# A change to a kernel

A Trainium2 kernel in Tile. Each change is traced through the code before it is run; then its result is given, and at the end why.

## The inputs

From the reference program:

~~~python
D_MODEL = 1024
BATCH = 1
SEQ = 512
DEPTH = 2
GRID_W = 64
CTX_LEN = 256
CONV_WIDTH = 512
CONV_K = 31
N_HEADS = 8
QK_DIM = 64
V_DIM = 2 * QK_DIM
ATTN_WIDTH = N_HEADS * V_DIM
QK_COLS = N_HEADS * 2 * QK_DIM
D_FF = 4 * D_MODEL
ROPE_BASE = 10000.0
N_FREQ_AXIS = QK_DIM // 4
Q_BLOCK = 128
EPS = 1e-6
CONV_OFF = 0
Q_OFF = CONV_OFF + 2 * CONV_WIDTH
K_OFF = Q_OFF + QK_COLS
V_OFF = K_OFF + QK_COLS
GATE_OFF = V_OFF + ATTN_WIDTH
IN_COLS = GATE_OFF + 2 * D_MODEL
kernel_name = "hybrid_conformer_diffattn_dit_block"
_drawn_inputs = setup_inputs
def setup_inputs(seed: int = 0) -> dict:
    key = jax.random.key(seed)
    ks = jax.random.split(key, 26)
    f = jnp.float32
    nrm = lambda k, shape, s: (jax.random.normal(k, shape, f) * s).astype(f)
    return {
        "x": nrm(ks[0], (BATCH, SEQ, D_MODEL), 1.0),
        "c": nrm(ks[1], (BATCH, D_MODEL), 1.0),
        "ctx": nrm(ks[2], (BATCH, CTX_LEN, D_MODEL), 1.0),
        "c_ctx": nrm(ks[3], (D_MODEL,), 1.0),
        "w_ada": nrm(ks[4], (DEPTH, D_MODEL, 6 * D_MODEL), 0.5 * D_MODEL ** -0.5),
        "b_ada": nrm(ks[5], (DEPTH, 6 * D_MODEL), 0.02),
        "norm1_g": 1.0 + nrm(ks[6], (DEPTH, D_MODEL), 0.02),
        "w_in": nrm(ks[7], (DEPTH, D_MODEL, IN_COLS), D_MODEL ** -0.5),
        "b_gate": nrm(ks[8], (DEPTH, 2 * D_MODEL), 0.02),
        "q_norm_g": 1.0 + nrm(ks[9], (DEPTH, QK_DIM), 0.02),
        "k_norm_g": 1.0 + nrm(ks[10], (DEPTH, QK_DIM), 0.02),
        "lam_q": nrm(ks[11], (DEPTH, 2, QK_DIM), 0.1),
        "lam_k": nrm(ks[12], (DEPTH, 2, QK_DIM), 0.1),
        "attn_norm_g": 1.0 + nrm(ks[13], (DEPTH, V_DIM), 0.02),
        "w_dw": nrm(ks[14], (DEPTH, CONV_K, CONV_WIDTH), CONV_K ** -0.5),
        "b_dw": nrm(ks[15], (DEPTH, CONV_WIDTH), 0.02),
        "conv_ln_g": 1.0 + nrm(ks[16], (DEPTH, CONV_WIDTH), 0.02),
        "conv_ln_b": nrm(ks[17], (DEPTH, CONV_WIDTH), 0.02),
        "w_conv_out": nrm(ks[18], (DEPTH, CONV_WIDTH, D_MODEL), CONV_WIDTH ** -0.5),
        "w_attn_out": nrm(ks[19], (DEPTH, ATTN_WIDTH, D_MODEL), ATTN_WIDTH ** -0.5),
        "w_out": nrm(ks[20], (DEPTH, D_MODEL, D_MODEL), D_MODEL ** -0.5),
        "norm2_g": 1.0 + nrm(ks[21], (DEPTH, D_MODEL), 0.02),
        "w_mlp1": nrm(ks[22], (DEPTH, D_MODEL, D_FF), D_MODEL ** -0.5),
        "w_mlp2": nrm(ks[23], (DEPTH, D_FF, D_MODEL), D_FF ** -0.5),
    }
def setup_inputs(seed=0):
    import zlib
    import numpy as np
    out = dict(_drawn_inputs(seed))
    spreads = {}
    factors = {'norm1_g': 8.0,
     'b_gate': 8.0,
     'q_norm_g': 8.0,
     'k_norm_g': 8.0,
     'lam_q': 6.775,
     'lam_k': 5.47,
     'attn_norm_g': 8.0,
     'b_dw': 8.0,
     'conv_ln_g': 8.0,
     'conv_ln_b': 8.0,
     'norm2_g': 4.277}
    for name, (base, spread) in spreads.items():
        noise = np.random.default_rng([zlib.crc32(name.encode()), seed]).standard_normal(out[name].shape)
        drawn = base * np.exp(spread * noise) if base else spread * noise
        out[name] = __import__('jax').numpy.asarray(drawn.astype(out[name].dtype))
    for name, factor in factors.items():
        out[name] = (out[name] * factor).astype(out[name].dtype)
    return out
~~~

## The kernel

This version passes the check below. Parts that the changes do not touch are left out, as marked.

~~~python
import math
from contextlib import ExitStack
import concourse.bass as bass
import concourse.tile as tile
from concourse import mybir
from concourse._compat import with_exitstack
F32 = mybir.dt.float32
F32R = mybir.dt.float32r
AF = mybir.ActivationFunctionType
ALU = mybir.AluOpType
AX = mybir.AxisListType
P = 128
D = 1024
KT = D // P
SEQ = 512
CTX = 256
NT = SEQ + CTX
NTT = NT // P
DEPTH = 2
H = 8
QK = 64
CW = 512
CT = CW // P
TAPS = 31
PAD = TAPS // 2
FF = 4096
EPS = 1e-6
Q_OFF = 2 * CW
K_OFF = Q_OFF + D
V_OFF = K_OFF + D
G_OFF = V_OFF + D
ZW = PAD + SEQ + PAD + CTX + PAD
ZC = PAD + SEQ + PAD
C_ID, C_ONE, C_SGN, C_COS, C_SIN, C_END = 0, 128, 256, 384, 640, 896
R_BADA, R_N1, R_N2, R_BG, R_BDW, R_LNG, R_LNB, R_ANG, R_C, R_CC, R_END = (
    0, 48, 56, 64, 80, 84, 88, 92, 93, 101, 109)
LAT = slice(0, SEQ)
CTXS = slice(SEQ, NT)
def f32(ap):
    return ap.bitcast(F32)
# ... lines 41 to 47 left out
):
    nc = tc.nc
    PSUM = bass.MemoryType.PSUM
    DRAM = bass.MemoryType.DRAM
    cpool = ctx.enter_context(tc.tile_pool(name="cpool", bufs=1))
    lpool = ctx.enter_context(tc.tile_pool(name="lpool", bufs=2))
    wpool = ctx.enter_context(tc.tile_pool(name="wpool", bufs=2))
    hpool = ctx.enter_context(tc.tile_pool(name="hpool", bufs=1))
    spool = ctx.enter_context(tc.tile_pool(name="spool", bufs=2))
    dpool = ctx.enter_context(tc.tile_pool(name="dpool", bufs=1, space=DRAM))
    psA = ctx.enter_context(tc.tile_pool(name="psA", bufs=2, space=PSUM))
    def mm_tile(name):
        return psA.tile([P, 512], F32, tag="mm", name=name)
    def split(hi, lo, src, lo_eng=None):
        nc.scalar.activation(out=hi, in_=src, func=AF.Copy)
        (lo_eng or nc.vector).tensor_tensor(out=lo, in0=src, in1=f32(hi), op=ALU.subtract)
    def raw_slab(src, name):
        r = state["tp"].tile([P, KT, 256], F32, tag="raw", name=name, bufs=state["nraw"])
        nc.sync.dma_start(r, src)
        return r
    def load_slab(src, name, shape=(KT, 256), lo_eng=None):
        r = state["tp"].tile([P, *shape], F32, tag="raw", name=f"r_{name}", bufs=state["nraw"])
# ... lines 70 to 74 left out
        hi = wpool.tile([P, *shape], F32R, tag="whi", name=f"h_{name}")
        lo = wpool.tile([P, *shape], F32R, tag="wlo", name=f"l_{name}")
# ... lines 77 to 81 left out
    def rows(src, col0, ncols):
        return src[:, col0 : col0 + ncols].rearrange("(k p) n -> p k n", p=P)
    def mm3(ps, st, mv, first, last):
        (sh, sl), (mh, ml) = st, mv
        nc.tensor.matmul(ps, sh, mh, start=first, stop=False)
        nc.tensor.matmul(ps, sh, ml, start=False, stop=False)
        nc.tensor.matmul(ps, sl, mh, start=False, stop=last)
    def fm_block(ps, w, m0, a, toks, nk=KT, lo_last=False):
        if lo_last:
            for k in range(nk):
# ... lines 92 to 101 left out
    cst = cpool.tile([P, C_COS], F32, name="cst")
# ... lines 103 to 105 left out
    mhalf = cpool.tile([P, 8], F32, name="mhalf")
    nc.gpsimd.memset(mhalf, -0.5)
    xs_d = [dpool.tile([P, KT, NT], F32, name=f"xs_d{i}") for i in range(DEPTH)]
    at_d = [dpool.tile([H, P, NT], F32, name=f"at_d{i}") for i in range(DEPTH)]
    rs_d = [dpool.tile([H, SEQ if i == DEPTH - 1 else NT], F32, name=f"rs_d{i}")
# ... lines 111 to 113 left out
    first = {}
    def qk_slab(i, h, lo_eng=None):
        return load_slab([(slice(0, P), rows(w_in[i], Q_OFF + h * P, P)),
                          (slice(P, 256), rows(w_in[i], K_OFF + h * P, P))], f"wqk{i}_{h}",
                         lo_eng=lo_eng)
    def v_slab(i, pr, lo_eng=None):
        return load_slab(rows(w_in[i], V_OFF + 256 * pr, 256), f"wv{i}_{pr}", lo_eng=lo_eng)
    def layer_params(i):
        L = {}
        mi = state["mi"]
        sm = state["tp"].tile([P, 512], F32, tag="t2k", bufs=state["nt"], name=f"sm{i}")
# ... lines 125 to 129 left out
        both = lpool.tile([P, 2, P], F32, tag="cols", name=f"cols{i}")
# ... lines 131 to 133 left out
        tmp = state["tp"].tile([P, 512], F32, tag="t2k", bufs=state["nt"], name=f"lp{i}")
        gr = lpool.tile([P, 2, QK], F32, tag="gr", name=f"gr{i}", bufs=1)
# ... lines 136 to 138 left out
        cs = state["tp"].tile([P, 512], F32, tag="t2k", bufs=state["nt"], name=f"cs{i}")
# ... lines 140 to 142 left out
        tC = lpool.tile([P, 4, 2, QK], F32, tag="tC", name=f"tC{i}", bufs=1)
        tS = lpool.tile([P, 4, 2, QK], F32, tag="tS", name=f"tS{i}", bufs=1)
# ... lines 145 to 165 left out
        nlam = lpool.tile([P, 1], F32, tag="nlam", name=f"nlam{i}")
        nc.vector.tensor_scalar(nlam, ps[:, 0:1], -lam_init, None, ALU.add)
        L["nlam"] = nlam
        ag = lpool.tile([P, 1], F32, tag="ag", name=f"ag{i}")
        nc.vector.tensor_scalar(ag, cols[:, R_ANG : R_ANG + 1], 1.0 - lam_init, None, ALU.mult)
        L["ag"] = ag
        L["ad"] = lpool.tile([P, 2, 48], F32, tag="ad", name=f"ad{i}")
        L["A1"] = lpool.tile([P, 2, KT], F32, tag="A1", name=f"A1{i}")
        L["A2"] = lpool.tile([P, 2, KT], F32, tag="A2", name=f"A2{i}")
        return L
    def ada_slab(i, L, s):
        mi = state["mi"]
        r = raw_slab(rows(w_ada[i], 256 * s, 256), f"ada{i}_{s}")
        ps = mi(f"adaps{i}_{s}")
        for k in range(KT):
            j = k % 4
            nc.tensor.matmul(ps[32 * j : 32 * j + 32, :256], cvec[:, k, :], r[:, k, :],
                             start=k < 4, stop=k >= 4, tile_position=(0, 32 * j))
        if state["nt"] == 3:
            sb = state["tp"].tile([P, 512], F32, tag="t2k", bufs=3, name=f"adasb{i}_{s}")[:, :256]
        else:
            sb = spool.tile([P, 512], F32, tag="dg", name=f"adasb{i}_{s}", bufs=1)[:, :256]
        nc.scalar.activation(out=sb, in_=ps[:, :256], func=AF.Copy)
        pc = ps[:, 256:512]
        for m in range(2):
            nc.tensor.transpose(pc[:, m * P : m * P + P], sb[:, m * P : m * P + P], ident)
        ad = L["ad"][:, :, 2 * s : 2 * s + 2]
        for q in range(2):
            nc.vector.tensor_reduce(
                out=ad[:, q], in_=pc.rearrange("p (m j r) -> p m j r", m=2, j=4)[:, :, :, q],
                axis=AX.X, op=ALU.add)
        nc.vector.tensor_tensor(
            out=ad, in0=ad,
            in1=L["cols"][:, R_BADA + 2 * s : R_BADA + 2 * s + 2].unsqueeze(1)
            .to_broadcast([P, 2, 2]),
            op=ALU.add)
    def ada_gain(L, which, ks=slice(0, KT)):
        par, r0, nm = ((1, R_N1, "A1"), (4, R_N2, "A2"))[which]
        for s in range(2):
            nc.vector.scalar_tensor_tensor(
                out=L[nm][:, s, ks], in0=L["ad"][:, s, par * KT + ks.start : par * KT + ks.stop],
                scalar=1.0, in1=L["cols"][:, r0 + ks.start : r0 + ks.stop],
                op0=ALU.add, op1=ALU.mult)
    def rstd_bcast(colsum, n, scale, name):
        ms = spool.tile([P, 8], F32, tag="ms", name=f"ms_{name}")
        nc.vector.tensor_scalar(ms[:, :n], colsum, scale, EPS, ALU.mult, ALU.add)
        nc.gpsimd.tensor_tensor(out=ms[:, :n], in0=ms[:, :n], in1=mhalf[:, :n], op=ALU.pow)
        dg = spool.tile([P, 4, P], F32, tag="dg", name=f"dg_{name}", bufs=1)
        for t in range(n):
            nc.vector.tensor_scalar(dg[:, t, :], ident, ms[:, t : t + 1], None, ALU.mult)
        return dg
    def bcast(ps, dg, n):
        nc.tensor.matmul(ps[:, : n * P], ones, dg[:, :n, :].rearrange("p t d -> p (t d)"),
                         start=True, stop=True)
    def norm_mod(xt, acc, toks, s, A, sh, hh, hl, name):
        mi = state["mi"]
        n = (toks.stop - toks.start) // P
        W = n * P
        ps = mi(f"nc_{name}")
        for t in range(n):
            lo = toks.start + t * P
            nc.tensor.matmul(ps[:, t : t + 1], acc[:, lo : lo + P], ones[:, 0:1],
                             start=True, stop=True)
        dg = rstd_bcast(ps[:, :n], n, 1.0 / D, name)
        rb = mi(f"nb_{name}")
        bcast(rb, dg, n)
        for k in range(KT):
            u = state["xp"].tile([P, 512], F32, tag="u", bufs=3, name=f"nu_{name}_{k}")
            nc.vector.scalar_tensor_tensor(
                out=u[:, :W], in0=xt[:, k, toks], scalar=A[:, s, k : k + 1], in1=rb[:, :W],
                op0=ALU.mult, op1=ALU.mult)
            o = u[:, :W] if k % 2 else hh[:, k, toks]
            nc.scalar.activation(out=o, in_=u[:, :W], func=AF.Identity, bias=sh[:, s, k : k + 1])
            if k % 2:
                split(hh[:, k, toks], hl[:, k, toks], u[:, :W], nc.gpsimd)
            else:
                nc.vector.scalar_tensor_tensor(
                    out=hl[:, k, toks], in0=u[:, :W], scalar=sh[:, s, k : k + 1],
                    in1=f32(hh[:, k, toks]), op0=ALU.add, op1=ALU.subtract)
    def sumsq(acc, xt, k, toks, name):
        if k == 0:
            nc.scalar.activation(out=acc[:, toks], in_=xt[:, k, toks], func=AF.Square)
        else:
            sq = state["xp"].tile([P, 512], F32, tag="u", bufs=3, name=f"nsq_{name}_{k}")
            W = toks.stop - toks.start
            nc.scalar.activation(out=sq[:, :W], in_=xt[:, k, toks], func=AF.Square)
            nc.vector.tensor_tensor(out=acc[:, toks], in0=acc[:, toks], in1=sq[:, :W], op=ALU.add)
    xpool = tc.tile_pool(name="xpool0", bufs=1, side="right", reuse_waits="tile")
    xp = xpool.__enter__()
    mpool = tc.tile_pool(name="mi0", bufs=2, space=PSUM)
    mp = mpool.__enter__()
    state["mi"] = lambda name: mp.tile([P, 512], F32, tag="mi", name=name)
    state["tp"], state["nraw"], state["nt"] = xp, 4, 3
    XN = xp.tile([P, KT, NT], F32, tag="XN", name="XN0")
    X = xp.tile([P, KT, NT], F32, tag="X", name="X0")
    stp_ = tc.tile_pool(name="stage", bufs=4, reuse_waits="tile")
    stp = stp_.__enter__()
    xns = [stp.tile([P, D], F32, tag="xn", name=f"xn{t}", bufs=2) for t in range(NTT)]
    xrs = []
    for t in range(NTT):
        xr = stp.tile([P, D], F32, tag="xr", name=f"xr{t}", bufs=4)
# ... lines 267 to 269 left out
        if t == 1:
            L = layer_params(0)
    w_qk = qk_slab(0, 0, nc.gpsimd)
    def flip(dst, src, t, name):
        for h in range(2):
            ps = mm_tile(f"{name}_{h}")
            for k in range(4):
                nc.tensor.transpose(ps[:, k * P : k * P + P],
                                    src[:, (4 * h + k) * P : (4 * h + k + 1) * P], ident)
            o = dst[:, 4 * h : 4 * h + 4, t * P : t * P + P]
            i_ = ps.rearrange("p (k d) -> p k d", k=4)
            if h == 0:
                nc.scalar.activation(out=o, in_=i_, func=AF.Copy)
            else:
                nc.vector.tensor_copy(o, i_)
    rs = xp.tile([P, 8], F32, name="rs")
    for t in range(NTT):
        xn = xns[t]
        nc.scalar.activation(out=xn, in_=xrs[t], func=AF.Square, accum_out=rs[:, t : t + 1])
        r = rs[:, t : t + 1]
        nc.vector.tensor_scalar(r, r, 1.0 / D, EPS, ALU.mult, ALU.add)
        nc.gpsimd.tensor_tensor(out=r, in0=r, in1=mhalf[:, 0:1], op=ALU.pow)
        nc.vector.tensor_scalar(xn, xrs[t], r, None, ALU.mult)
        flip(X, xrs[t], t, f"xT{t}")
        flip(XN, xn, t, f"nT{t}")
    cvec = cpool.tile([P, KT, 32], F32, name="cvec")
    nc.gpsimd.memset(cvec, 0.0)
    sg = xp.tile([P, 16], F32, name="sg")
    nc.scalar.activation(out=sg, in_=L["cols"][:, R_C : R_C + 16], func=AF.Sigmoid)
    for s in range(2):
        nc.vector.tensor_tensor(
            out=cvec[:, :, s], in0=L["cols"][:, R_C + 8 * s : R_C + 8 * s + 8],
            in1=sg[:, 8 * s : 8 * s + 8], op=ALU.mult)
    hh = hpool.tile([P, KT, NT], F32R, tag="hh", name="h1h_0")
    hl = hpool.tile([P, KT, NT], F32R, tag="hl", name="h1l_0")
    ps_qk = [mm_tile(f"qk0_0_{t}") if t < 2 else
             mp.tile([P, 512], F32, tag="q0", name=f"qk0_0_{t}", bufs=4) for t in range(NTT)]
    def qk_part(k):
        for t in range(NTT):
            ts = slice(t * P, t * P + P)
            mm3(ps_qk[t][:, :256], (hh[:, k, ts], hl[:, k, ts]),
                (w_qk[0][:, k, :], w_qk[1][:, k, :]), k == 0, k == KT - 1)
    for q in range(4):
        ada_slab(0, L, 4 + q)
        ada_slab(0, L, q)
        ada_gain(L, 0, slice(2 * q, 2 * q + 2))
        for k in (2 * q, 2 * q + 1):
            for s, g in ((0, LAT), (1, CTXS)):
                nc.vector.tensor_scalar(XN[:, k, g], XN[:, k, g], L["A1"][:, s, k : k + 1],
                                        L["ad"][:, s, k : k + 1], ALU.mult, ALU.add)
                split(hh[:, k, g], hl[:, k, g], XN[:, k, g])
        if q:
            qk_part(2 * q - 2)
            qk_part(2 * q - 1)
    qk_part(KT - 2)
    qk_part(KT - 1)
    first["ps"], first["w"] = ps_qk, w_qk
    first["v"] = v_slab(0, 0, nc.gpsimd)
    with tc.issue_after(state["load"].ins):
        nc.sync.dma_start(xs_d[0], X)
    for pl in (stp_, xpool):
        pl.__exit__(None, None, None)
    early = (mpool,)
    def turn_tile(name):
        return mp.tile([P, 512], F32, tag="q0", name=name, bufs=4)
    for i in range(DEPTH):
        last = i == DEPTH - 1
        groups = [LAT] if last else [LAT, CTXS]
        halves = [slice(0, 256), slice(256, 512)] + ([] if last else [CTXS])
        qt_n = 4 if last else NTT
        nv = SEQ if last else NT
        cols = L["cols"]
        wi = w_in[i]
        qpool = tc.tile_pool(name=f"qpool{i}", bufs=2, side="right", reuse_waits="tile")
        qp = qpool.__enter__()
        apool = tc.tile_pool(name=f"apool{i}", bufs=2, reuse_waits="tile")
        ap = apool.__enter__()
        state["tp"], state["nraw"] = ap, 1
        def tp_tile(name):
            return pX.tile([P, 512], F32, tag="tp", name=name)
        def hst(k, t):
            s = slice(t * P, t * P + P)
            return hh[:, k, s], hl[:, k, s]
        zt = [None] * CT
        Z = None
        conv_w = {}
        CONV_NEXT = {("a", 0): ("a", 1), ("a", 1): ("g", 0), ("g", 0): ("g", 1)}
        def conv_load(part, s):
            return load_slab(rows(wi, (CW if part == "g" else 0) + 256 * s, 256), f"wc{part}{i}_{s}")
        def conv_a(s):
            nonlocal Z
            if Z is None:
                Z = qp.tile([P, CT, ZC if last else ZW], F32, tag="qk", name=f"z{i}")
                for z0 in (0, PAD + SEQ) if last else (0, PAD + SEQ, ZC + CTX):
                    nc.gpsimd.memset(Z[:, :, z0 : z0 + PAD], 0.0)
            w = conv_w.pop(("a", s), None) or conv_load("a", s)
            for m in range(2):
                cc = 2 * s + m
                z = zt[cc] = Z[:, cc]
                for g in groups:
                    W = g.stop - g.start
                    ps = mm_tile(f"ca{i}_{cc}_{g.start}")
                    fm_block(ps[:, :W], w, m * P, lambda k: (hh[:, k], hl[:, k]), g)
                    z0 = PAD if g is LAT else ZC
                    nc.scalar.activation(out=z[:, z0 : z0 + W], in_=ps[:, :W], func=AF.Copy)
                    if m == 0 and g is LAT:
                        conv_w[CONV_NEXT["a", s]] = conv_load(*CONV_NEXT["a", s])
                    yield 5.3 if g is LAT else 2.7
        def conv_g(s):
            w = conv_w.pop(("g", s), None) or conv_load("g", s)
            for m in range(2):
                cc = 2 * s + m
                for g in groups:
                    W = g.stop - g.start
                    ps = mm_tile(f"cg{i}_{cc}_{g.start}")
                    fm_block(ps[:, :W], w, m * P, lambda k: (hh[:, k], hl[:, k]), g)
                    z0 = PAD if g is LAT else ZC
                    sgt = ap.tile([P, 768], F32, tag="e0", name=f"sg{i}_{cc}_{g.start}", bufs=2)
                    nc.scalar.activation(out=sgt[:, :W], in_=ps[:, :W], func=AF.Sigmoid)
                    zz = zt[cc][:, z0 : z0 + W]
                    nc.vector.tensor_tensor(out=zz, in0=zz, in1=sgt[:, :W], op=ALU.mult)
                    if m == 0 and g is LAT and s == 0:
                        conv_w["g", 1] = conv_load("g", 1)
                    yield 5.3 if g is LAT else 2.7
        wg = {}
        def gate_slab(half, s, lo_eng=None):
            wg[half, s] = load_slab(rows(wi, G_OFF + half * D + 256 * s, 256),
                                    f"wg{i}_{half}_{s}", lo_eng=lo_eng)
        def conv_g1_ahead():
            g = conv_g(1)
            yield next(g)
            gate_slab(1, 0, nc.gpsimd)
            yield from g
            gate_slab(1, 1)
        QKt, Vt = {}, {}
        hq = QK // 2
        def qk_head(h):
            pre = first.pop("ps") if h == 0 else []
            w = first.pop("w") if h == 0 else qk_slab(i, h, both)
            QA = qp.tile([P, 4 * NT + 2 * nv], F32R, tag="qk", name=f"qk{i}_{h}")
            QH = QA[:, : 4 * NT].rearrange("p (g d) -> p g d", g=4)
            QL = QA[:, 4 * NT :].rearrange("p (g d) -> p g d", g=2)
            R = ap.tile([P, NTT, 4], F32, tag="rqk", name=f"rqk{i}_{h}")
            QKt[h] = QH, QL, R
            def project(t):
                given = t < len(pre)
                ps = pre[t] if given else mm_tile(f"qk{i}_{h}_{t}")
                for k in range(0 if given else KT):
                    mm3(ps[:, :256], hst(k, t), (w[0][:, k], w[1][:, k]), k == 0, k == KT - 1)
                rw = ap.tile([P, 4, QK], F32, tag="rw", name=f"rw{i}_{h}_{t}", bufs=4)
                nc.scalar.activation(out=rw, in_=ps[:, :256].rearrange("p (g d) -> p g d", g=4),
                                     func=AF.Copy)
                sq = ap.tile([P, 4, QK], F32, tag="sc", name=f"sq{i}_{h}_{t}", bufs=4)
                nc.scalar.activation(out=sq, in_=rw, func=AF.Square)
                r = R[:, t]
                nc.vector.tensor_reduce(out=r, in_=sq, axis=AX.X, op=ALU.add)
                nc.gpsimd.tensor_scalar(r, r, 64.0 * EPS, None, ALU.add)
                nc.gpsimd.tensor_tensor(out=r, in0=r, in1=mhalf[:, :4], op=ALU.pow)
                (nc.gpsimd if last or t > 3 else nc.vector).tensor_tensor(
                    out=rw[:, 2:4], in0=rw[:, 2:4],
                    in1=R[:, t, 2:4].unsqueeze(2).to_broadcast([P, 2, QK]), op=ALU.mult)
                d = ap.tile([P, 4, 2, QK], F32, tag="dup", name=f"dup{i}_{h}_{t}", bufs=3)
                if t < 4:
                    a = ap.tile([P, 4, QK], F32, tag="sc", name=f"ra{i}_{h}_{t}", bufs=4)
                    b = ap.tile([P, 4, QK], F32, tag="sc", name=f"rb{i}_{h}_{t}", bufs=4)
                    v4 = rw.rearrange("p (s m) d -> p s m d", s=2)
                    bv = b.rearrange("p (s m) d -> p s m d", s=2)
                    nc.gpsimd.tensor_tensor(
                        out=a.rearrange("p (s m) d -> p s m d", s=2), in0=v4,
                        in1=L["tC"][:, t].unsqueeze(2).to_broadcast([P, 2, 2, QK]), op=ALU.mult)
                    for lo, o in ((0, hq), (hq, 0)):
                        nc.gpsimd.tensor_tensor(
                            out=bv[:, :, :, lo : lo + hq], in0=v4[:, :, :, o : o + hq],
                            in1=L["tS"][:, t, :, lo : lo + hq].unsqueeze(2)
# ... lines 444 to 447 left out
                else:
                    for s in range(2):
                        nc.gpsimd.tensor_tensor(
                            out=d[:, 2 * s : 2 * s + 2],
                            in0=rw[:, 2 * s : 2 * s + 2].unsqueeze(2).to_broadcast([P, 2, 2, QK]),
# ... lines 453 to 455 left out
            def turn(t, d):
                nm = f"qkT{i}_{h}_{t}"
                tp = turn_tile(nm) if turn_tile else mm_tile(nm)
                for g in range(4):
                    nc.tensor.transpose(tp[:, g * P : g * P + P],
                                        d[:, g].rearrange("p a d -> p (a d)"), ident)
                tpv = tp.rearrange("p (g d) -> p g d", g=4)
# ... lines 463 to 468 left out
            def ctx_keys():
                ps = mm_tile(f"kc{i}_{h}")
                fm_block(ps[:, :CTX], w, P, lambda k: (hh[:, k], hl[:, k]), CTXS)
                kc = ap.tile([P, 4, QK], F32, tag="sc", name=f"kc{i}_{h}", bufs=4)
                kc = kc.rearrange("p g d -> p (g d)")
                nc.scalar.activation(out=kc, in_=ps[:, :CTX], func=AF.Copy)
                return kc
            def ctx_norm(kc):
                tp = mm_tile(f"kcT{i}_{h}")
                for j in range(2):
                    nc.tensor.transpose(tp[:, j * P : j * P + P], kc[:, j * P : j * P + P], ident)
                rw = ap.tile([P, 4, QK], F32, tag="rw", name=f"rwc{i}_{h}", bufs=4)
                nc.scalar.activation(out=rw, in_=tp[:, :256].rearrange("p (g d) -> p g d", g=4),
                                     func=AF.Copy)
                sq = ap.tile([P, 4, QK], F32, tag="sc", name=f"sqc{i}_{h}", bufs=4)
                nc.scalar.activation(out=sq, in_=rw, func=AF.Square)
                r = R[:, 4]
                nc.vector.tensor_reduce(out=r, in_=sq, axis=AX.X, op=ALU.add)
                nc.gpsimd.tensor_scalar(r, r, 64.0 * EPS, None, ALU.add)
                nc.gpsimd.tensor_tensor(out=r, in0=r, in1=mhalf[:, :4], op=ALU.pow)
                nc.vector.tensor_tensor(out=rw, in0=rw, in1=r.unsqueeze(2).to_broadcast([P, 4, QK]),
                                        op=ALU.mult)
                d = ap.tile([P, 4, 2, QK], F32, tag="dup", name=f"dupc{i}_{h}", bufs=3)
                nc.gpsimd.tensor_tensor(
                    out=d, in0=rw.unsqueeze(2).to_broadcast([P, 4, 2, QK]),
                    in1=L["gr"][:, 1].unsqueeze(1).unsqueeze(1).to_broadcast([P, 4, 2, QK]),
                    op=ALU.mult)
                return d
            def ctx_turn(d):
                tp = mm_tile(f"kcD{i}_{h}")
                for g in range(4):
                    nc.tensor.transpose(tp[:, g * P : g * P + P],
                                        d[:, g].rearrange("p a d -> p (a d)"), ident)
                tpv = tp.rearrange("p (j m d) -> p m j d", j=2, m=2)
                o = QH[:, 2:4, CTXS].rearrange("p m (j d) -> p m j d", j=2)
                nc.scalar.activation(out=o, in_=tpv, func=AF.Copy)
                nc.vector.tensor_tensor(out=o[QK:], in0=tpv[QK:], in1=f32(o[QK:]),
                                        op=ALU.subtract)
            done = []
            for t in range(qt_n):
                done.append((t, project(t)))
                yield 2.7
                if t >= 2:
                    turn(*done.pop(0))
                    yield 0.5
            if last:
                kc = ctx_keys()
                yield 2.7
                turn(*done.pop(0))
                yield 0.5
                d = ctx_norm(kc)
                yield 0.3
                late.append(lambda: turn(*done.pop(0)))
                late.append(lambda: ctx_turn(d))
            else:
                for _ in range(2):
                    late.append(lambda: turn(*done.pop(0)))
        late = []
        def with_late(gen):
            old, late[:] = list(late), []
            for c_ in gen:
                yield c_
                if old:
                    old.pop(0)()
                    yield 0.5
            for f_ in old:
                f_()
                yield 0.5
        def v_pair(pr):
            w = first.pop("v") if pr == 0 and "v" in first else v_slab(i, pr, both)
            vh, vl = (ap.tile([P, NTT, 256], F32R, tag=tg, name=f"{tg}{i}_{pr}")
                      for tg in ("vh", "vl"))
            for j in range(2):
                Vt[2 * pr + j] = vh[:, :, j * P : j * P + P], vl[:, :, j * P : j * P + P]
            for t in range(NTT):
                ps = mm_tile(f"v{i}_{pr}_{t}")
                for k in range(KT):
                    mm3(ps[:, :256], hst(k, t), (w[0][:, k, :], w[1][:, k, :]),
                        k == 0, k == KT - 1)
                split(vh[:, t], vl[:, t], ps[:, :256])
                yield 2.7
        def attend(h):
            QH, QL, R = QKt[h]
            vh, vl = Vt[h]
            U = {}
            def scores(t):
                u, j = t // 2, t % 2
                lat = u < 2
                nk, kb = (NTT, 0) if lat else (2, 4)
                nkey = nk * P
                if j == 0:
                    ng = 2 if lat else 1
                    U[u] = dict(
                        nk=nk, kb=kb, gw=nk // ng,
                        wT=[[ap.tile([P, 3, 256], F32R, tag=tg, name=f"{tg}{i}_{h}_{u}_{g}",
                                     bufs=3) for tg in ("wth", "wtl")] for g in range(ng)],
                        es2=ap.tile([P, 2], F32, tag="es2", name=f"es2{i}_{h}_{u}"))
# ... lines 566 to 568 left out
                st = ap.tile([P, 8], F32, tag="st", name=f"st{nm}", bufs=4)
                for m in range(2):
                    S = pS.tile([P, 768], F32, tag="S", name=f"S{nm}_{m}")
                    for lo, hi in ((0, 512), (512, 768)):
                        lo = max(lo, kb * P)
                        if hi <= lo:
                            continue
                        o = slice(lo - kb * P, hi - kb * P)
                        nc.tensor.matmul(S[:, o], QH[:, m, ts], QH[:, 2 + m, lo:hi],
                                         start=True, stop=False)
                        nc.tensor.matmul(S[:, o], QL[:, m, ts], QH[:, 2 + m, lo:hi],
                                         start=False, stop=True)
                    nc.vector.tensor_reduce(out=st[:, m : m + 1], in_=S[:, :nkey], axis=AX.X,
                                            op=ALU.max, negate=True)
                    nc.gpsimd.tensor_tensor(out=st[:, m : m + 1], in0=st[:, m : m + 1],
                                            in1=R[:, t, m : m + 1], op=ALU.mult)
                    e = ap.tile([P, 768], F32, tag=f"e{m}", name=f"e{m}{nm}", bufs=2 - m)
# ... lines 586 to 590 left out
                nc.vector.tensor_scalar(st[:, 5:6], st[:, 4:5], st[:, 2:3], L["nlam"],
                                        ALU.mult, ALU.mult)
                nc.gpsimd.tensor_tensor(out=st[:, 6:7], in0=st[:, 2:3], in1=st[:, 2:3],
                                        op=ALU.mult)
                nc.gpsimd.tensor_scalar(U[u]["es2"][:, j : j + 1], st[:, 6:7], EPS, None, ALU.mult)
                nc.vector.scalar_tensor_tensor(
                    out=es[0][:, :nkey], in0=es[1][:, :nkey], scalar=st[:, 5:6],
                    in1=es[0][:, :nkey], op0=ALU.mult, op1=ALU.add)
                W[t] = es[0]
            def turn(t):
                u, j = t // 2, t % 2
                wt, gw = W.pop(t), U[u]["gw"]
                js = slice(j * P, j * P + P)
                for g, (th, tl) in enumerate(U[u]["wT"]):
                    tp = tp_tile(f"wT{i}_{h}_{t}_{g}")
                    for q in range(gw):
                        kk = g * gw + q
                        nc.tensor.transpose(tp[:, q * P : q * P + P],
                                            wt[:, kk * P : kk * P + P], ident)
                    split(th[:, :gw, js], tl[:, :gw, js],
                          tp[:, : gw * P].rearrange("p (q d) -> p q d", q=gw))
            def values(u):
                d = U[u]
                nk, kb, gw = d["nk"], d["kb"], d["gw"]
                av = pX.tile([P, 512], F32, tag="av", name=f"av{i}_{h}_{u}")
                for kk in range(nk):
                    th, tl = d["wT"][kk // gw]
                    q = kk % gw
                    mm3(av[:, :256], (vh[:, kb + kk, :], vl[:, kb + kk, :]),
                        (th[:, q, :], tl[:, q, :]), kk == 0, kk == nk - 1)
                sq = ap.tile([P, 256], F32, tag="osq", name=f"osq{i}_{h}_{u}", bufs=1)
                nc.scalar.activation(out=sq, in_=av[:, :256], func=AF.Square)
                uo = ap.tile([P, 256], F32, tag="uo", name=f"uo{i}_{h}_{u}")
# ... lines 624 to 626 left out
            def finish(u):
                d = U.pop(u)
                pc = d["av"][:, 256:258]
                for j in range(2):
                    nc.tensor.matmul(pc[:, j : j + 1], d["sq"][:, j * P : j * P + P],
                                     ones[:, 0:1], start=True, stop=True)
                r = rsall[:, h * qt_n + 2 * u : h * qt_n + 2 * u + 2]
                for j in range(2):
                    nc.scalar.activation(out=r[:, j : j + 1], in_=pc[:, j : j + 1],
                                         func=AF.Identity, scale=1.0 / P,
                                         bias=d["es2"][:, j : j + 1])
                nc.gpsimd.tensor_tensor(out=r, in0=r, in1=mhalf[:, :2], op=ALU.pow)
            alone = h == H - 1
            W = {}
            nt = qt_n
            todo = []
            for t in range(nt):
                scores(t)
                yield 2.7 if t < 4 else 3.0 if alone else 0.9
                todo.append((0.7 if t < 4 else 0.25, turn, t))
                if t % 2:
                    todo += [((2.0 if t < 4 else 0.7) + 2.0 * alone, values, t // 2),
                             (0.45 + 1.0 * alone, finish, t // 2)]
                if t == 0:
                    continue
                for _ in range(2):
                    if len(todo) > 1:
                        c_, f_, a_ = todo.pop(0)
                        f_(a_)
                        yield c_
            carry.extend(todo)
        carry = []
        rsall = spool.tile([P, H * qt_n], F32, tag="rsall", name=f"rsall{i}", bufs=1)
        def spill_rstd():
            n = H * qt_n
            ps = mm_tile(f"rsT{i}")
            nc.tensor.transpose(ps[:n, :P], rsall, ident)
            row = spool.tile([P, 4, P], F32, tag="dg", name=f"rst{i}", bufs=1)[:, 0]
            nc.vector.tensor_copy(row[:n], ps[:n, :P])
            nc.sync.dma_start(rs_d[i].rearrange("h (t p) -> (h t) p", p=P), row[:n])
            yield 0.5
        def drain(gen):
            for _ in gen:
                pass
        def chain_(*gens):
            for g in gens:
                yield from g
        def with_carry(gen):
            old, carry[:] = list(carry), []
            for n, cst_ in enumerate(gen):
                yield cst_
                for _ in range(2):
                    if old:
                        c_, f_, a_ = old.pop(0)
                        f_(a_)
                        yield c_
            for c_, f_, a_ in old:
                f_(a_)
                yield c_
        def rest_of(steps):
            for c_, f_, a_ in steps:
                f_(a_)
                yield c_ + 2.0
        def merge(main, fill, ratio):
            due = 0.0
            for cst_ in main:
                due += cst_ * ratio
                while fill is not None and due > 0:
                    try:
                        due -= next(fill)
                    except StopIteration:
                        fill = None
            if fill is not None:
                drain(fill)
        def part(gen, n):
            for _ in range(n):
                c_ = next(gen, None)
                if c_ is None:
                    return
                yield c_
        head0, v0 = qk_head(0), v_pair(0)
        if last:
            drain(part(head0, 2))
            drain(part(v0, 1))
            for _ in range(2):
                drain(part(head0, 1))
                drain(part(v0, 1))
                drain(part(head0, 1))
            drain(part(v0, 1))
            drain(part(head0, 2))
            drain(part(v0, 1))
            drain(part(head0, 1))
            drain(part(v0, 1))
        else:
            drain(part(head0, 2))
            drain(part(v0, 2))
            for _ in range(NTT - 2):
                drain(part(head0, 1))
                drain(part(v0, 1))
                drain(part(head0, 1))
        drain(head0)
        drain(v0)
        turn_tile = None
        for pl in early:
            pl.__exit__(None, None, None)
        pspool = tc.tile_pool(name=f"psS{i}", bufs=2, space=PSUM, reuse_waits="tile")
        pS = pspool.__enter__()
        psx = tc.tile_pool(name=f"psX{i}", bufs=1, space=PSUM, reuse_waits="tile")
        pX = psx.__enter__()
        att_cost = 23.03 if last else 27.37
        vgen = None
        for h in range(H):
            fill, fc = [], 0.0
            if h + 1 < H:
                qk = qk_head(h + 1)
                if h == 0 and late:
                    qk = with_late(qk)
                    drain(part(qk, 4))
                fill.append(qk)
                fc += 17.0
            rest, rc = iter(()), 2.0
            if h < 6:
                if h % 2 == 0:
                    vgen = v_pair(h // 2 + 1)
                rest = part(vgen, 3 if h % 2 == 0 else 4)
                rc = 8.1
            if h == H - 1:
                rest = chain_(conv_a(0), conv_a(1), conv_g(0), conv_g1_ahead())
                rc = 24.0 if last else 38.0
            fill.append(with_late(rest))
            fc += rc
            main = with_carry(attend(h))
            if h == H - 1:
                main = chain_(main, rest_of(carry))
            merge(main, chain_(*fill), fc / att_cost)
        drain(spill_rstd())
        for pl in (psx, pspool, apool):
            pl.__exit__(None, None, None)
        gpool = tc.tile_pool(name=f"gpool{i}", bufs=1, reuse_waits="tile")
        gp = gpool.__enter__()
        state["tp"], state["nraw"], state["nt"] = gp, 2, 4
        mcp = tc.tile_pool(name=f"psC{i}", bufs=2, space=PSUM, reuse_waits="tile")
        mc = mcp.__enter__()
        mip = tc.tile_pool(name=f"psM{i}", bufs=4, space=PSUM, reuse_waits="tile")
        mi_ = mip.__enter__()
        state["mi"] = lambda name: mi_.tile([P, 512], F32, tag="mi", name=name)
        def ps_for(g, name):
            if g.start:
                return mc.tile([P, 512], F32, tag="mc", name=name)
            return mm_tile(name)
        def g3(name, dt=F32):
            return gp.tile([P, NT], dt, tag="g3", name=name, bufs=16)
        wdc = L["wdc"]
        CV = nv if last else SEQ + PAD + CTX
        CA = qp.tile([P, CT, CV], F32, tag="qk", name=f"cacc{i}")
        ca = [CA[:, cc] for cc in range(CT)]
        def taps():
            for cc in range(CT):
                for t in range(TAPS):
# ... lines 786 to 790 left out
                    else:
                        nc.vector.scalar_tensor_tensor(
                            out=ca[cc][:, :CV], in0=zt[cc][:, t : t + CV], scalar=wcol,
                            in1=ca[cc][:, :CV], op0=ALU.mult, op1=ALU.add)
                    yield
        tap = taps()
        per_gate, per_ya = (6, 7) if last else (7, 6)
        def some_taps(n):
            for _ in range(n):
                next(tap, None)
        branch = [(h, g) for g in groups for h in range(0, H, 512 // (g.stop - g.start))]
        ready = []
        def branch_load(h, g):
            W = g.stop - g.start
            per = 512 // W
            r = gp.tile([P, 512], F32, tag="t2k", bufs=4,
                        name=f"ar{i}_{h}_{g.start}").rearrange("p (h d) -> p h d", h=per)
            nc.sync.dma_start(r, at_d[i][h : h + per, :, g].rearrange("h p d -> p h d"))
            rb = gp.tile([P, 512], F32, tag="ar", bufs=3, name=f"arb{i}_{h}_{g.start}")
# ... lines 810 to 816 left out
        for half, lst in ((1, ga), (0, gc)):
            for s in range(4):
                if (half, s) not in wg:
                    gate_slab(half, s)
                if half == 0 and s == 3:
                    for hg in branch[:4]:
                        branch_load(*hg)
                w = wg.pop((half, s))
                for m in range(2):
                    mb = 2 * s + m
                    t = g3(f"g{i}_{half}_{mb}")
                    lst[mb] = t
                    for g in groups:
                        W = g.stop - g.start
                        ps = ps_for(g, f"gt{i}_{half}_{mb}_{g.start}")
                        fm_block(ps[:, :W], w, m * P, lambda k: (hh[:, k], hl[:, k]), g)
                        bcol = R_BG + half * KT + mb
                        nc.scalar.activation(out=t[:, g], in_=ps[:, :W], func=AF.Sigmoid,
                                             bias=cols[:, bcol : bcol + 1])
                    some_taps(per_gate)
                    if m == 0 and not state.get("ada_done"):
                        ada_slab(i, L, 8 + 4 * half + s)
        cgr = [(0, SEQ, 0)] + ([] if last else [(SEQ + PAD, CTX, SEQ)])
        CH = qp.tile([P, CT, nv], F32R, tag="qk", name=f"ch{i}")
        def layer_norm():
            bank, vs = {}, {}
            for a0, W, t0 in cgr:
                mu = bank[t0] = state["mi"](f"ln{i}_{t0}")
                tot = gp.tile([P, 512], F32, tag="ar", bufs=3, name=f"tot{i}_{t0}")[:, :W]
                for cc in range(1, CT):
                    nc.vector.tensor_tensor(
                        out=tot, in0=ca[0][:, a0 : a0 + W] if cc == 1 else tot,
                        in1=ca[cc][:, a0 : a0 + W], op=ALU.add)
                nc.tensor.matmul(mu[:, :W], ones, tot, start=True, stop=True)
                v = vs[t0] = gp.tile([P, 512], F32, tag="t2k", bufs=4, name=f"vs{i}_{t0}")
                for cc in range(CT):
# ... lines 853 to 857 left out
                    else:
                        sq = gp.tile([P, 512], F32, tag="ar", bufs=3, name=f"csq{i}_{t0}_{cc}")
# ... lines 860 to 871 left out
            for a0, W, t0 in cgr:
                rb = bank[t0]
                bcast(rb, dg[t0], W // P)
                for cc in range(CT):
# ... lines 876 to 880 left out
                    sgt = gp.tile([P, 512], F32, tag="ar", bufs=3, name=f"cs{i}_{t0}_{cc}")
# ... lines 882 to 891 left out
        for s in range(4):
# ... lines 893 to 895 left out
            for g in groups:
                W = g.stop - g.start
# ... lines 898 to 910 left out
        CL = hpool.tile([P, KT, NT], F32R, tag="hl", name=f"cl{i}")
# ... lines 912 to 916 left out
        for s in range(2):
# ... lines 918 to 922 left out
            for m in range(4):
                mb = 4 * s + m
                for g in groups:
                    W = g.stop - g.start
# ... lines 927 to 932 left out
                for g in groups:
                    rr[g.start] = gp.tile([P, 512], F32, tag="ar", bufs=3,
# ... lines 935 to 947 left out
        xpool = tc.tile_pool(name=f"xpool{i + 1}", bufs=1, side="right", reuse_waits="tile")
        xp = xpool.__enter__()
        X = xp.tile([P, KT, NT], F32, tag="X", name=f"X{i + 1}")
        acc = xp.tile([P, NT], F32, tag="acc", name=f"acc{i}_2")
# ... lines 952 to 954 left out
        def residual(mb, g, ps, gate):
            W = g.stop - g.start
            s = int(g.start >= SEQ)
            nc.vector.scalar_tensor_tensor(
                out=X[:, mb, g], in0=ps[:, :W], scalar=gate[:, s, mb : mb + 1], in1=X[:, mb, g],
                op0=ALU.mult, op1=ALU.add)
        def out_block(w, s, g, m, hidden, gate, nm, stats):
            mb = 2 * s + m
            W = g.stop - g.start
            ps = ps_for(g, f"{nm}_{mb}_{g.start}")
            fm_block(ps[:, :W], w, m * P, hidden, g)
            residual(mb, g, ps, gate)
            if stats:
                sumsq(acc, X, mb, g, f"s{nm}_{g.start}")
# ... lines 969 to 989 left out
        h2h = hpool.tile([P, KT, NT], F32R, tag="hh", name=f"h2h{i}")
        h2l = hpool.tile([P, KT, NT], F32R, tag="hl", name=f"h2l{i}")
        def norm2(g):
            norm_mod(X, acc, g, int(g.start >= SEQ), L["A2"], sh2, h2h, h2l, f"n2_{i}_{g.start}")
        w1 = {}
        def mlp1_slab(cch, s):
            w1[cch, s] = load_slab(rows(w_mlp1[i], 1024 * cch + 256 * s, 256),
                                   f"w1_{i}_{cch}_{s}", lo_eng=nc.gpsimd if not last and cch + s < 2 else None)
# ... lines 998 to 1000 left out
        if not last:
            Ln = layer_params(i + 1)
            acc = xp.tile([P, NT], F32, tag="acc", name=f"acc{i}_3")
            ada_todo = list(range(24))
            hh = hpool.tile([P, KT, NT], F32R, tag="hh", name=f"h1h_{i + 1}")
            hl = hpool.tile([P, KT, NT], F32R, tag="hl", name=f"h1l_{i + 1}")
        for cch in range(4):
            fh, fl = [None] * KT, [None] * KT
            def hidden(w, mb, m, g):
                W = g.stop - g.start
                ps = ps_for(g, f"f{i}_{cch}_{mb}_{g.start}")
                fm_block(ps[:, :W], w, m * P, lambda k: (h2h[:, k], h2l[:, k]), g)
                r = gp.tile([P, 512], F32, tag="ar", bufs=3, name=f"fr{i}_{cch}_{mb}_{g.start}")
                nc.scalar.activation(out=r[:, :W], in_=ps[:, :W], func=AF.Relu)
                nc.scalar.activation(out=fh[mb][:, g], in_=r[:, :W], func=AF.Square)
                nc.gpsimd.tensor_tensor(out=r[:, :W], in0=r[:, :W], in1=r[:, :W], op=ALU.mult)
                nc.vector.tensor_tensor(out=fl[mb][:, g], in0=r[:, :W], in1=f32(fh[mb][:, g]),
                                        op=ALU.subtract)
# ... lines 1019 to 1036 left out
            def norm1(g):
                if g is CTXS:
                    qk_start()
                norm_mod(X, acc, g, int(g.start >= SEQ), Ln["A1"], Ln["ad"][:, :, 0:KT], hh, hl,
                         f"n1_{i + 1}_{g.start}")
            def qk_start():
                w = first["w"]
                ps = first["ps"] = [(mm_tile if t < 2 else state["mi"])(f"qk{i + 1}_0_{t}")
                                    for t in range(4)]
                for k in range(KT):
                    for t in range(4):
                        ts = slice(t * P, t * P + P)
                        mm3(ps[t][:, :256], (hh[:, k, ts], hl[:, k, ts]),
                            (w[0][:, k, :], w[1][:, k, :]), k == 0, k == KT - 1)
            def after(s):
# ... lines 1052 to 1056 left out
                if fin and last:
                    for t in range(4):
# ... lines 1059 to 1062 left out
                        ot = gp.tile([P, 512], F32, tag="t2k", bufs=4, name=f"ot{s}_{t}")
# ... lines 1064 to 1077 left out
        if not last:
# ... lines 1079 to 1082 left out
            L = Ln
# ... lines 1084 to 1088 left out
_INS = ['x', 'c', 'ctx', 'c_ctx', 'w_ada', 'b_ada', 'norm1_g', 'w_in', 'b_gate', 'q_norm_g',
        'k_norm_g', 'lam_q', 'lam_k', 'attn_norm_g', 'w_dw', 'b_dw', 'conv_ln_g', 'conv_ln_b',
        'w_conv_out', 'w_attn_out', 'w_out', 'norm2_g', 'w_mlp1', 'w_mlp2']
_OUTS = [((1, SEQ, D), 'float32')]
# ... lines 1093 to 1112 left out
def _small(g):
    import numpy as np
    a = np.zeros((DEPTH, P, 2, P), np.float32)
    for i in range(DEPTH):
        for r, v in ((R_BADA, g["b_ada"][i]), (R_N1, g["norm1_g"][i]), (R_N2, g["norm2_g"][i]),
                     (R_BG, g["b_gate"][i]), (R_BDW, g["b_dw"][i]), (R_LNG, g["conv_ln_g"][i]),
                     (R_LNB, g["conv_ln_b"][i]), (R_ANG, g["attn_norm_g"][i]),
                     (R_C, g["c"][0]), (R_CC, g["c_ctx"])):
            rows = v.reshape(-1, P)
            a[i, r : r + len(rows), 0] = rows
        a[i, : TAPS * CT, 1] = g["w_dw"][i].reshape(TAPS * CT, P)
    return a
def kernel(**inputs):
# ... lines 1126 to 1135 left out
    for name, a in given.items():
        arrays[f"in_{name}_dram"] = a
        args.append(nc.dram_tensor(f"in_{name}_dram", a.shape, _mybir.dt.from_np(a.dtype), kind="ExternalInput").ap())
    for i, (shape, dtype) in enumerate(_OUTS):
        dt = _mybir.dt.from_np(_np.dtype(dtype))
        args.append(nc.dram_tensor(f"out_{i}_dram", shape, dt, kind="ExternalOutput").ap())
# ... lines 1142 to 1147 left out
~~~

## The check

Each version is built for the chip and then run in the instruction-level simulator with its race detector on. The run must end, and the outputs must be finite and agree with the reference within bounds. A version can fail by a data race, a semaphore race, a deadlock, NaN or inf, wrong values, a read of memory that it has not written, or a refusal by the build. The simulator fills memory that was never written with NaN and refuses most reads of bytes that still belong to an earlier tile. Tile gives a tile its slot at its first write; tiles of one tag take their slots in the order in which the code first writes them, while other ready work may be reordered; a deadlock over slots is found when the kernel is built.

## Change 1, to the kernel above

~~~diff
--- before.py
+++ after.py
@@ -309,7 +309,16 @@
             ts = slice(t * P, t * P + P)
             mm3(ps_qk[t][:, :256], (hh[:, k, ts], hl[:, k, ts]),
                 (w_qk[0][:, k, :], w_qk[1][:, k, :]), k == 0, k == KT - 1)
+    def v_part(ks):
+        w = first["v"]
+        for k in ks:
+            for t in range(NTT):
+                for a, b, e in ((hh, 0, False), (hh, 1, False), (hl, 0, k == KT - 1)):
+                    nc.tensor.matmul(ps_qk[t][:, 256:], a[:, k, t * P : t * P + P], w[b][:, k, :],
+                                     start=False, stop=e, skip_group_check=True)
     for q in range(4):
+        if q == 2:
+            first["v"] = v_slab(0, 0, nc.gpsimd)
         ada_slab(0, L, 4 + q)
         ada_slab(0, L, q)
         ada_gain(L, 0, slice(2 * q, 2 * q + 2))
@@ -321,10 +330,12 @@
         if q:
             qk_part(2 * q - 2)
             qk_part(2 * q - 1)
+        if q == 3:
+            v_part(range(2))
     qk_part(KT - 2)
     qk_part(KT - 1)
+    v_part(range(2, KT))
     first["ps"], first["w"] = ps_qk, w_qk
-    first["v"] = v_slab(0, 0, nc.gpsimd)
     with tc.issue_after(state["load"].ins):
         nc.sync.dma_start(xs_d[0], X)
     for pl in (stp_, xpool):
@@ -535,12 +546,17 @@
                 f_()
                 yield 0.5
         def v_pair(pr):
+            pre = ps_qk if i == 0 and pr == 0 else []
             w = first.pop("v") if pr == 0 and "v" in first else v_slab(i, pr, both)
             vh, vl = (ap.tile([P, NTT, 256], F32R, tag=tg, name=f"{tg}{i}_{pr}")
                       for tg in ("vh", "vl"))
             for j in range(2):
                 Vt[2 * pr + j] = vh[:, :, j * P : j * P + P], vl[:, :, j * P : j * P + P]
             for t in range(NTT):
+                if pre:
+                    split(vh[:, t], vl[:, t], pre[t][:, 256:])
+                    yield 0.0
+                    continue
                 ps = mm_tile(f"v{i}_{pr}_{t}")
                 for k in range(KT):
                     mm3(ps[:, :256], hst(k, t), (w[0][:, k, :], w[1][:, k, :]),
@@ -718,12 +734,21 @@
             drain(part(head0, 1))
             drain(part(v0, 1))
         else:
-            drain(part(head0, 2))
-            drain(part(v0, 2))
+            head1 = qk_head(1)
+            for _ in range(2):
+                drain(part(head0, 1))
+                drain(part(v0, 1))
             for _ in range(NTT - 2):
                 drain(part(head0, 1))
                 drain(part(v0, 1))
+                drain(part(head1, 1))
                 drain(part(head0, 1))
+            drain(head0)
+            for f_ in list(late):
+                late.pop(0)
+                drain(part(head1, 2))
+                f_()
+            drain(head1)
         drain(head0)
         drain(v0)
         turn_tile = None
@@ -737,7 +762,7 @@
         vgen = None
         for h in range(H):
             fill, fc = [], 0.0
-            if h + 1 < H:
+            if h + 1 < H and (h or last):
                 qk = qk_head(h + 1)
                 if h == 0 and late:
                     qk = with_late(qk)
@@ -750,6 +775,8 @@
                     vgen = v_pair(h // 2 + 1)
                 rest = part(vgen, 3 if h % 2 == 0 else 4)
                 rc = 8.1
+                if not last and h < 2:
+                    rest, rc = (vgen, 16.2) if h == 0 else (iter(()), 2.0)
             if h == H - 1:
                 rest = chain_(conv_a(0), conv_a(1), conv_g(0), conv_g1_ahead())
                 rc = 24.0 if last else 38.0
~~~

### Trace

1. Hunks, in order.
 - `v_part(ks)` is new: matmuls into `ps_qk[t][:, 256:]` with `start=False`.
 - `first["v"] = v_slab(...)` moves to `q == 2` (tags raw, whi, wlo).
 - `v_part(range(2))` is issued at q = 3, and `v_part(range(2, KT))` after the last `qk_part`.
 - `v_pair` for i = 0, pr = 0 reads `pre[t][:, 256:]` and does no matmuls.
 - The non-last opening interleaves head0, v0 and head1 (tags dup, rw, sc, mm, q0, and "qk" in qp).
 - The head loop skips `qk_head(1)` at h = 0, and `rest`/`rc` change for h < 2.

2. Shapes of `v_part`. The stationary operand is `a[:, k, t*P:t*P+P]`, 128×128 F32R; the moving operand is `w[b][:, k, :]`, 128×256; the output is fp32 columns 256 to 511 of a 2 KiB bank. The products are hh·w0, hh·w1 and hl·w0, the same three as `mm3`. k = 0, 1 come from the first call and 2 to 7 from the second, so each k is added once. Values agree with the removed loop.

3. Does `start=False` on the first V matmul add to stale data? The mm banks held earlier fp32 transposes, so bits in columns 256 to 511 may be set. `qk_part(0)` issues `start=True` in each of the six banks at q = 1. The Trainium skill's PSUM page says such a matmul clears the bits of the whole 2 KiB bank on the quadrants written, here all four. V at k = 0 then overwrites and sets its bits, and later k add.

4. Could a later `start=True` in the bank clear V's bits? `qk_part` passes `k == 0` only, and q = 1 precedes q = 3. Between the V calls only QK k = 6, 7 are issued, with start False. The PSUM page's idiom of `first_mm` on the first matmul only, with groups on disjoint columns, is met. Matmuls complete in program order, and QK k = 0 needs hh[0] and the earlier `w_qk`, while V also needs a slab traced later; two TensorE instructions on one tile keep queue order.

5. Group checks. QK ends with `stop` at k = 7 before the V matmuls k = 2 to 7; those carry `skip_group_check=True` and `start=False`, so they open no group. The printed lines show nothing that refuses this.

6. Who reads the banks? `project(t)` copies `ps[:, :256]` on ScalarE, and `split` reads `[:, 256:]` on ScalarE and VectorE. Both are traced after all V writes of the same tile. Tile serializes different engines on one bank of a tensor, so neither PE against ScalarE nor ScalarE against VectorE collides.

7. Weights. whi and wlo have 2 slots: w_qk0, then v0. Head1's slab is third and takes w_qk0's slot, which frees after `qk_part(7)`; v1 takes v0's slot, which frees after the last V matmul. No later slab is needed before those. `first["v"]` is assigned at q = 2, before `v_part` reads it at q = 3. `load_slab` is partly left out. `issue_after(state["load"].ins)` now names an instruction that is no later than before, so it adds no backward edge.

8. PSUM slots. ps_qk fills mm (2) and q0 (4). The first two trips do project(0), v(0), project(1), v(1), which frees both mm banks. Head1's project(0) in trip 1 takes mm. In that trip project(2) and v(2) free one q0 bank before head0's turn(0) asks for one. The extra reader of each bank, the split, precedes the turn that needs it.

9. Does dup (3 slots) lock up with two heads? Call head0's tiles d and head1's e. First writes run d0 d1 d2 e0 d3 e1 d4 e2 d5 e3 e4 e5. Turns run d0 d1 d2 e0 d3 e1 d4 e2 d5 e3, then e4 and e5 late.
 - e0 needs turn d0, which comes later in the code. That turn needs only d0 and a q0 bank, not e0, so it can go first.
 - Middle: d4 needs turn e0, which needs e0 and a bank. If banks rotate, that bank is ps_qk[5], freed by head0's rw and v0's split at t = 5.
 - End: e5 needs turn d5, traced before it.
 Write order and turn order match, so the waits only point backward in that sequence.

10. rw (4 slots): head0's t = 5 is index 8 and needs index 4, head0's t = 3, read into a and b; even d3, written from those, needs turn d1 only. So the bank in step 9 is reachable. sc (4 slots): a and b are held until d is written, two per project, so the next project's pair also fits and the one after waits for d. That d waits for a turn three earlier, which uses no sc. The lines 444 to 447 and 463 to 468 are left out; the chain uses only the tags printed.

11. Generator counts. Head0 takes 2 trips plus 4×2: project(2), turn 0, …, project(5), turn 3. `drain(head0)` then appends turns 4 and 5 to `late`. Head1 has had project 0, 1, 2 and turn 0. The loop over `list(late)` pops each, runs head1's project 3, turn 1, then d4; project 4, turn 2, then d5. `drain(head1)` does project 5 and turn 3 and leaves two entries of its own. v0 gets 2 + 4 = 6 steps, all six t. Thus QKt[0] is complete before `attend(0)`.

12. Head1's late turns: at h = 0 the fill is `with_late(vgen)`, which captures them and runs them among v_pair(1)'s six steps, before `attend(1)`. `turn_tile` is None by then, so they use mm and not the closed mpool. Every earlier turn ran before `pl.__exit__`.

13. h = 0 drains all of vgen, so Vt[2] and Vt[3] exist; h = 1 uses `iter(())` and `with_late` still flushes head 2's late turns. The replaced `part(vgen, …)` objects were never started. At h = 2 a new vgen begins. "qk" and rqk (2 slots each) hold heads 0 and 1, and head 2 waits for `attend(0)`. For i = 1 the condition `(h or last)` keeps the old path, and `pre` is empty there.

14. Weighing: no step produced a fault. The riskiest access is the V accumulation that starts with `start=False` beside QK; it is closed by `k == 0` in `qk_part`, issued at q = 1 in the same bank. The second risk is dup with two heads, closed by matching write and turn orders. The forecast is that the version passes; what remains is the handling of the interleaved groups and the unseen lines.

Verdict before the run: it passes the check (chance of passing: 82 in 100).

### Result

The version passed the check.

## Why change 1 passed

A near version read memory that it had not written, or went out of bounds:

~~~text
RuntimeError: Attempt to read data for sbuf tensor qk0_0_848 (id: 62) accessed memory that's potentially conflicting with
  - ada0_7_572 (line 65, id: 57)
~~~

From that version to this one:

~~~diff
--- before.py
+++ after.py
@@ -744,4 +744,5 @@
                 drain(part(head1, 1))
                 drain(part(head0, 1))
+            drain(head0)
             for f_ in list(late):
                 late.pop(0)
~~~

`scores` for head 0 reads every key column: `QH[:, 2 + m, lo:hi]` covers 0 to 768 when `lat`. Key tiles 4 and 5 are written only by head 0's last two `turn` calls, which `qk_head` puts into `late` after its last yield. The ten `part` steps (2 + 4·2) stop at that yield, so nothing is in `late` yet.

The added `drain(head0)` resumes the generator past it. The loop `for f_ in list(late)` then finds two entries, and its `f_()` calls write tiles 4 and 5 before `attend(0)` is traced.

Without the line, the loop runs over an empty list. `drain(head1)` and the later `drain(head0)` leave four entries in `late`. They run only inside `with_late(vgen)`, interleaved with `attend(0)`, whose first scores are traced earlier. Tile builds dependencies from the traced accesses, so no wait covers a write that comes later.

The message fits: `qk0_0` is the QA tile of `qpool`, on the right side as `xpool` was, and it was read where `ada0_7`'s slab bytes still stood. The reader is likely `scores(0)`, the first traced read of those columns; the message names the two tensors and the slab's line, not the reading instruction.

V in the QK banks is sound by the skill's PSUM page: the only `start=True` per bank comes first, and the columns are disjoint.

The trace in hindsight. The forecast was right. Step 11 decided it: it counted "2 trips plus 4×2", said that `drain(head0)` then appends turns 4 and 5 to `late`, and closed with QKt[0] complete before `attend(0)`. The near run confirms that dependence. Step 14 names the V accumulation as the riskiest access, not this one. Step 7's remark on `state["load"]` and step 10's chain rest partly on left-out lines. The pass settles the doubts on `skip_group_check`, on the dup rotation with two heads and on V beside QK in one bank, for the builder and simulator only; the chip is not run.

To carry over. When generators are stepped by fixed counts, check whether code after the last yield has run before a list that it fills is consumed, and whether the write of the columns that a reader takes is traced before that reader.
